# A change to a kernel

A Trainium2 kernel in Tile. Each change is traced through the code before it is run; then its result is given, and at the end why.

## The inputs

From the reference program:

~~~python
D_MODEL = 1024
BATCH = 1
SEQ = 1024
DEPTH = 1
W_BRANCH = D_MODEL
N_BRANCH = 3
POOL_WINDOWS = (2, 4, 8, 16)
N_POOL_GROUPS = len(POOL_WINDOWS)
POOL_GROUP = W_BRANCH // N_POOL_GROUPS
SHORT_CONV = 3
CONFORMER_CONV = 31
LN_EPS = 1e-5
ALPHA = (2 * DEPTH) ** 0.25
BETA = (8 * DEPTH) ** -0.25
SPLIT_SIZES = (
    W_BRANCH, W_BRANCH,
    W_BRANCH, W_BRANCH, W_BRANCH, W_BRANCH,
    W_BRANCH, W_BRANCH, W_BRANCH,
    N_BRANCH * D_MODEL,
)
IN_COLS = int(sum(SPLIT_SIZES))
SPLIT_IDX = [int(v) for v in np.cumsum(SPLIT_SIZES)[:-1]]
kernel_name = "gated_parallel_pool_shortconv_conformer_trunk"
_drawn_inputs = setup_inputs
def setup_inputs(seed: int = 0) -> dict:
    key = jax.random.key(seed)
    ks = jax.random.split(key, 20)
    L, D, W = DEPTH, D_MODEL, W_BRANCH
    n = lambda k, shp, s: jax.random.normal(k, shp, jnp.float32) * s
    return {
        "x": n(ks[0], (BATCH, SEQ, D), 1.0),
        "c": n(ks[1], (BATCH, D), 1.0),
        "w_ada": n(ks[2], (L, D, 3 * D), 0.5 * D ** -0.5),
        "b_ada": n(ks[3], (L, 3 * D), 0.02),
        "w_in": n(ks[4], (L, D, IN_COLS), D ** -0.5),
        "b_in": n(ks[5], (L, IN_COLS), 0.02),
        "pool_w": n(ks[6], (L, N_POOL_GROUPS, POOL_GROUP, POOL_GROUP), POOL_GROUP ** -0.5),
        "pool_scale": 1.0 + n(ks[7], (L, W), 0.1),
        "sc_w": n(ks[8], (L, SHORT_CONV, W), SHORT_CONV ** -0.5),
        "sc_b": n(ks[9], (L, W), 0.02),
        "cf_w": n(ks[10], (L, CONFORMER_CONV, W), CONFORMER_CONV ** -0.5),
        "cf_b": n(ks[11], (L, W), 0.02),
        "cf_ln_g": 1.0 + n(ks[12], (L, W), 0.05),
        "cf_ln_b": n(ks[13], (L, W), 0.02),
        "w_branch": n(ks[14], (L, N_BRANCH, W, D), BETA * W ** -0.5),
        "w_out": n(ks[15], (L, D, D), BETA * D ** -0.5),
        "ln_g": 1.0 + n(ks[16], (L, D), 0.05),
        "ln_b": n(ks[17], (L, D), 0.02),
    }
def setup_inputs(seed=0):
    import zlib
    import numpy as np
    out = dict(_drawn_inputs(seed))
    spreads = {}
    factors = {'b_ada': 8.0,
     'b_in': 8.0,
     'pool_scale': 8.0,
     'sc_b': 64.0,
     'cf_w': 2.97,
     'cf_b': 24.2,
     'cf_ln_g': 44.42,
     'cf_ln_b': 64.0,
     'ln_b': 2.881}
    for name, (base, spread) in spreads.items():
        noise = np.random.default_rng([zlib.crc32(name.encode()), seed]).standard_normal(out[name].shape)
        drawn = base * np.exp(spread * noise) if base else spread * noise
        out[name] = __import__('jax').numpy.asarray(drawn.astype(out[name].dtype))
    for name, factor in factors.items():
        out[name] = (out[name] * factor).astype(out[name].dtype)
    return out
~~~

## The kernel

This version passes the check below.

~~~python
from collections import deque
from contextlib import ExitStack
import concourse.bass as bass
import concourse.tile as tile
from concourse import mybir
from concourse._compat import with_exitstack
from concourse.masks import make_identity
F32 = mybir.dt.float32
F32R = mybir.dt.float32r
AF = mybir.ActivationFunctionType
ALU = mybir.AluOpType
PSUM = bass.MemoryType.PSUM
DRAM = bass.MemoryType.DRAM
P = 128
D = 1024
S = 1024
NT = D // P
HALF = 512
EPS = 1e-5
ALPHA = 2.0 ** 0.25
WINDOWS = (2, 4, 8, 16)
K31 = 31
BIG_SLOTS = 43
RAW_BUFS = 2
SPLIT_BUFS = 5
TAPS = 3
C_AV, C_AG, C_BB, C_BC, C_BH, C_BG, C_CA, C_CB, C_CG, C_M = (i * D for i in range(10))
@with_exitstack
def kernel_body(
    ctx: ExitStack,
    tc: tile.TileContext,
    x, c, w_ada, b_ada, w_in, b_in, pool_w, pool_scale, sc_w, sc_b,
    cf_w, cf_b, cf_ln_g, cf_ln_b, w_branch, w_out, ln_g, ln_b,
    out,
):
    nc = tc.nc
    x, out = x[0], out[0]
    w_ada, w_in, w_branch, w_out = w_ada[0], w_in[0], w_branch[0], w_out[0]
    const = ctx.enter_context(tc.tile_pool(name="const", bufs=1))
    big = ctx.enter_context(tc.tile_pool(name="big", bufs=BIG_SLOTS))
    wraw = ctx.enter_context(tc.tile_pool(name="wraw", bufs=RAW_BUFS))
    wspl = ctx.enter_context(tc.tile_pool(name="wspl", bufs=SPLIT_BUFS))
    small = ctx.enter_context(tc.tile_pool(name="small", bufs=4))
    ps_main = ctx.enter_context(tc.tile_pool(name="ps_main", bufs=3, space=PSUM))
    ps_misc = ctx.enter_context(tc.tile_pool(name="ps_misc", bufs=2, space=PSUM))
    dram = ctx.enter_context(tc.tile_pool(name="dram", bufs=1, space=DRAM))
    def slot(name, dt=F32):
        return big.tile([P, D], dt, tag="big", name=name)
    def main_ps(name):
        return ps_main.tile([P, D], F32, tag="main", name=name)
    def misc_ps(name):
        return ps_misc.tile([P, HALF], F32, tag="misc", name=name)
    def f32(ap):
        return ap.bitcast(F32)
    marks = {}
    def after(late, early):
        tc.add_manual_dep(
            late.ins, early.ins.name,
            mybir.DependencyInfo(mybir.DependencyClass.NoSync, mybir.DependencyReason.DATA),
            reason="slot order",
        )
        return late
    def split(hi, lo, src, mark=None):
        first = nc.scalar.activation(hi, src, AF.Identity)
        if mark is not None:
            after(first, mark)
        nc.vector.tensor_tensor(out=lo, in0=src, in1=f32(hi), op=ALU.subtract)
    def mm3(ps, wh, wl, rh, rl, start, stop):
        nc.tensor.matmul(ps, wl, rh, start=start, stop=False)
        nc.tensor.matmul(ps, wh, rl, start=False, stop=False)
        nc.tensor.matmul(ps, wh, rh, start=False, stop=stop)
    ident = const.tile([P, P], F32, name="ident")
    make_identity(nc, ident)
    ones = const.tile([P, P], F32, name="ones")
    nc.gpsimd.memset(ones, 1.0)
    mean_w = const.tile([P, P], F32, name="mean_w")
    nc.gpsimd.memset(mean_w, 1.0 / D)
    mean_r = const.tile([P, P], F32R, name="mean_r")
    nc.vector.tensor_copy(out=mean_r, in_=mean_w)
    neg_half = const.tile([P, NT], F32, name="neg_half")
    nc.gpsimd.memset(neg_half, -0.5)
    inv_cnt = const.tile([P, 16], F32, name="inv_cnt")
    for t in range(16):
        nc.gpsimd.memset(inv_cnt[:, t : t + 1], 1.0 / (t + 1))
    def rows_of(vec):
        return vec.rearrange("(r p) -> r p", p=P)
    def columns(name, parts, q, cols=None):
        n = sum(a.shape[0] for a in parts)
        rows = slot(f"{name}_rows")[:n, :P]
        at = 0
        for a in parts:
            q.dma_start(out=rows[at : at + a.shape[0], :], in_=a)
            at += a.shape[0]
        if cols is None:
            cols = const.tile([P, n], F32, name=name)
        ps = misc_ps(f"{name}_ps")
        nc.tensor.transpose(ps[:, :n], rows, ident[:n, :n])
        nc.vector.tensor_copy(out=cols, in_=ps[:, :n])
        return cols
    ada_cols = columns("ada_cols", [rows_of(c[0]), rows_of(b_ada[0][: 2 * D])], nc.scalar)
    c_sig = const.tile([P, NT], F32, name="c_sig")
    nc.scalar.activation(c_sig, ada_cols[:, :NT], AF.Sigmoid)
    c_act = const.tile([P, NT], F32, name="c_act")
    nc.vector.tensor_mul(c_act, ada_cols[:, :NT], c_sig)
    u_hi = [slot(f"uh{k}", F32R) for k in range(NT)]
    u_lo = [slot(f"ul{k}", F32R) for k in range(NT)]
    def rstd_of(name, var, n=1):
        r = small.tile([P, n], F32, tag=f"rstd{n}", name=name)
        nc.vector.tensor_scalar_add(r, var, EPS)
        nc.gpsimd.tensor_tensor(out=r, in0=r, in1=neg_half[:, :n], op=ALU.pow)
        return r
    def stats_of(name, t):
        st = small.tile([P, 2, 6], F32, tag="st", name=f"st_{name}")
        for h in range(2):
            nc.vector.bn_stats(out=st[:, h, :], in_=t[:, h * HALF : (h + 1) * HALF])
        mv = small.tile([P, 2], F32, tag="mv", name=f"mv_{name}")
        nc.vector.bn_aggr(out=mv, in_=st.rearrange("p a b -> p (a b)"))
        return mv
    xn = []
    def ln0(i):
        t = slot(f"x{i}")
        nc.sync.dma_start(out=t, in_=x[i * P : (i + 1) * P, :])
        mv = stats_of(f"x{i}", t)
        r = rstd_of(f"r{i}", mv[:, 1:2])
        nmr = small.tile([P, 1], F32, tag="nmr", name=f"nmr{i}")
        nc.vector.tensor_scalar(
            out=nmr, in0=mv[:, 0:1], scalar1=r, scalar2=-1.0, op0=ALU.mult, op1=ALU.mult
        )
        nc.scalar.activation(t, t, AF.Identity, bias=nmr, scale=r)
        xn.append(t)
    def ada_load(k):
        raw = []
        for s in range(2):
            lo = s * D + k * P
            t = slot(f"ada{s}_{k}").rearrange("p (k c) -> p k c", c=P)
            nc.sync.dma_start(out=t, in_=w_ada[:, lo : lo + P].rearrange("(k p) c -> p k c", p=P))
            raw.append(t)
        return raw
    def ada_mod(k, raw):
        ps = misc_ps(f"mod{k}")
        for s in range(2):
            acc = small.tile([P, P], F32, tag="acc", name=f"acc{k}_{s}", bufs=2)
            nc.scalar.activation(acc, raw[s][:, 0, :], AF.Identity, scale=c_act[:, 0:1])
            for kk in range(1, NT):
                nc.vector.scalar_tensor_tensor(
                    out=acc, in0=raw[s][:, kk, :], scalar=c_act[:, kk : kk + 1], in1=acc,
                    op0=ALU.mult, op1=ALU.add,
                )
            nc.tensor.matmul(ps[:, s : s + 1], acc, ones[:, 0:1], start=True, stop=True)
        mod = small.tile([P, 2], F32, tag="mod", name=f"mod{k}", bufs=8)
        b = ada_cols[:, NT:].rearrange("p (s k) -> p s k", s=2)[:, :, k]
        nc.vector.tensor_add(mod, ps[:, :2], b)
        nc.vector.tensor_scalar_add(mod[:, 1:2], mod[:, 1:2], 1.0)
        return mod
    def make_u(k, h, mod):
        ps = misc_ps(f"tr{k}_{h}")
        for i in range(4):
            nc.tensor.transpose(
                ps[:, i * P : (i + 1) * P], xn[4 * h + i][:, k * P : (k + 1) * P], ident
            )
        sl = slice(h * HALF, (h + 1) * HALF)
        t = slot(f"ut{k}_{h}")[:, :HALF]
        nc.scalar.activation(t, ps, AF.Identity, bias=mod[:, 0:1], scale=mod[:, 1:2])
        nc.vector.tensor_copy(out=u_hi[k][:, sl], in_=t)
        nc.vector.tensor_tensor(
            out=u_lo[k][:, sl], in0=t, in1=f32(u_hi[k][:, sl]), op=ALU.subtract
        )
    class Job:
        def __init__(self, name, src, rhs, after, run=None):
            self.name, self.src, self.rhs, self.after = name, src, rhs, after
            self.run_own = run
        def load(self):
            self.raw = wraw.tile([P, D], F32, tag="raw", name=f"raw_{self.name}")
            n = self.src.shape[0] // P
            width = n * self.src.shape[1]
            self.width = width
            nc.sync.dma_start(
                out=self.raw[:, :width].rearrange("p (k c) -> p k c", k=n),
                in_=self.src.rearrange("(k p) c -> p k c", p=P),
            )
        def split(self):
            self.w = []
            for at in range(0, self.width, HALF):
                w = wspl.tile([P, 2, HALF], F32R, tag="w", name=f"w_{self.name}_{at}")
                split(w[:, 0], w[:, 1], self.raw[:, at : at + HALF])
                self.w.append(w)
        def run(self):
            if self.run_own is not None:
                self.run_own(self.w)
                return
            ps = main_ps(f"ps_{self.name}")
            rh, rl = self.rhs()
            for k in range(NT):
                w, ks = self.w[k // 4], slice(k % 4 * P, (k % 4 + 1) * P)
                for h in range(2):
                    sl = slice(h * HALF, (h + 1) * HALF)
                    mm3(
                        ps[:, sl], w[:, 0, ks], w[:, 1, ks],
                        rh[k][:, sl], rl[k][:, sl], k == 0, k == NT - 1,
                    )
            self.after(ps)
    jobs = []
    def proj(col, after):
        jobs.append(
            Job(f"p{col}", w_in[:, col : col + P], lambda: (u_hi, u_lo), after)
        )
    def bias(col):
        return bin_cols[:, col // P : col // P + 1]
    def silu(name, ps, col):
        t = slot(name)
        nc.scalar.activation(t, ps, AF.Sigmoid, bias=bias(col))
        nc.vector.scalar_tensor_tensor(
            out=t, in0=ps, scalar=bias(col), in1=t, op0=ALU.add, op1=ALU.mult
        )
        return t
    def split_slots(name, src, mark=None):
        hi, lo = slot(f"{name}h", F32R), slot(f"{name}l", F32R)
        split(hi, lo, src, mark)
        return hi, lo
    conv_todo = deque()
    conv = {"n": 0, "sum": None}
    h_dram = [dram.tile([P, S], F32, name=f"h_dram{j}") for j in range(NT)]
    def c_pair(j):
        keep = {}
        def after_b(ps):
            col = C_CB + j * P
            keep["s"] = slot(f"cs{j}")
            nc.scalar.activation(keep["s"], ps, AF.Sigmoid, bias=bias(col))
        def after_a(ps):
            col = C_CA + j * P
            g = keep["s"]
            nc.vector.scalar_tensor_tensor(
                out=g, in0=ps, scalar=bias(col), in1=g, op0=ALU.add, op1=ALU.mult
            )
            conv_todo.append([j, g, None, 0])
        proj(C_CB + j * P, after_b)
        proj(C_CA + j * P, after_a)
    def conv_step(n):
        while n > 0 and conv_todo:
            item = conv_todo[0]
            j, g, h, s = item
            w = cfw_cols[:, (K31 - 1 - s) * NT + j : (K31 - 1 - s) * NT + j + 1]
            if s == 0:
                h = item[2] = slot(f"h{j}")
                nc.scalar.activation(h, g, AF.Identity, bias=vec("cf_b", j), scale=w)
            else:
                nc.vector.scalar_tensor_tensor(
                    out=h[:, s:], in0=g[:, : S - s], scalar=w, in1=h[:, s:],
                    op0=ALU.mult, op1=ALU.add,
                )
                n -= 1
            item[3] = s + 1
            if s == K31 - 1:
                conv_todo.popleft()
                if conv["sum"] is None:
                    conv["sum"] = slot("hsum")
                    nc.vector.tensor_copy(out=conv["sum"], in_=h)
                else:
                    nc.vector.tensor_add(conv["sum"], conv["sum"], h)
                nc.gpsimd.dma_start(out=h_dram[j], in_=h)
                conv["n"] += 1
    pooled, pps, y = {}, {}, {}
    def a_v(ct):
        col = C_AV + ct * P
        def after(ps):
            w = WINDOWS[ct // 2]
            v = slot(f"v{ct}")
            nc.scalar.activation(v, ps, AF.Identity, bias=bias(col))
            s, step = v, 1
            while step < w:
                n = slot(f"s{ct}_{step}")
                nc.scalar.copy(n[:, :step], s[:, :step])
                nc.vector.tensor_add(n[:, step:], s[:, step:], s[:, : S - step])
                s, step = n, 2 * step
            head = small.tile([P, 16], F32, tag="head", name=f"head{ct}", bufs=2)
            nc.vector.tensor_mul(head[:, : w - 1], s[:, : w - 1], inv_cnt[:, : w - 1])
            nc.vector.scalar_tensor_tensor(
                out=s, in0=s, scalar=1.0 / w, in1=v, op0=ALU.mult, op1=ALU.subtract
            )
            nc.vector.tensor_sub(s[:, : w - 1], head[:, : w - 1], v[:, : w - 1])
            pooled[ct] = split_slots(f"pool{ct}", s)
        proj(col, after)
    sg_a = {}
    def a_g(ct):
        col = C_AG + ct * P
        def after(ps):
            sg_a[ct] = silu(f"sga{ct}", ps, col)
        proj(col, after)
    def a_pool(g):
        def run(w):
            wv = w[0].rearrange("p s (i o) -> p s i o", i=2)
            for o in range(2):
                ct = 2 * g + o
                ps = main_ps(f"pool_ps{ct}")
                for i in range(2):
                    for h in range(2):
                        sl = slice(h * HALF, (h + 1) * HALF)
                        ph, pl = pooled[2 * g + i]
                        mm3(
                            ps[:, sl], wv[:, 0, i, o * P : (o + 1) * P],
                            wv[:, 1, i, o * P : (o + 1) * P], ph[:, sl], pl[:, sl], i == 0, i == 1,
                        )
                t = sg_a.pop(ct)
                nc.vector.scalar_tensor_tensor(
                    out=t, in0=ps, scalar=vec("pool_scale", ct), in1=t, op0=ALU.mult, op1=ALU.mult
                )
                y[ct] = split_slots(f"ya{ct}", t)
        jobs.append(Job(f"pool{g}", pool_w[0][g], None, None, run=run))
    def b_tile(ct):
        keep = {}
        def after_c(ps):
            keep["c"] = slot(f"bc{ct}")
            nc.scalar.activation(keep["c"], ps, AF.Identity, bias=bias(C_BC + ct * P))
        def after_h(ps):
            g = keep["c"]
            nc.vector.scalar_tensor_tensor(
                out=g, in0=ps, scalar=bias(C_BH + ct * P), in1=g, op0=ALU.add, op1=ALU.mult
            )
            a = keep["a"] = slot(f"ba{ct}")
            nc.scalar.activation(
                a, g, AF.Identity, bias=vec("sc_b", ct), scale=vec("sc_w", 2 * NT + ct)
            )
            for s in (1, 2):
                nc.vector.scalar_tensor_tensor(
                    out=a[:, s:], in0=g[:, : S - s], scalar=vec("sc_w", (2 - s) * NT + ct),
                    in1=a[:, s:], op0=ALU.mult, op1=ALU.add,
                )
        def after_b(ps):
            a = keep["a"]
            nc.vector.scalar_tensor_tensor(
                out=a, in0=ps, scalar=bias(C_BB + ct * P), in1=a, op0=ALU.add, op1=ALU.mult
            )
        def after_g(ps):
            a = keep["a"]
            t = silu(f"bg{ct}", ps, C_BG + ct * P)
            nc.vector.tensor_mul(t, t, a)
            y[ct] = split_slots(f"yb{ct}", t)
        proj(C_BC + ct * P, after_c)
        proj(C_BH + ct * P, after_h)
        proj(C_BB + ct * P, after_b)
        proj(C_BG + ct * P, after_g)
    def c_norm():
        while conv_todo:
            conv_step(K31)
        hs = conv["sum"]
        sh, sl_ = split_slots("hsum", hs, marks["z"])
        ps = main_ps("mean_ps")
        for h in range(2):
            sl = slice(h * HALF, (h + 1) * HALF)
            nc.tensor.matmul(ps[:, sl], mean_r, sl_[:, sl], start=True, stop=False)
            nc.tensor.matmul(ps[:, sl], mean_r, sh[:, sl], start=False, stop=True)
        mean = slot("mean")
        nc.scalar.copy(mean, ps)
        hs = []
        q = None
        for j in range(NT):
            t = slot(f"hc{j}")
            after(nc.sync.dma_start(out=t, in_=h_dram[j]), marks["z"])
            nc.vector.tensor_sub(t, t, mean)
            sq = slot(f"sq{j}")
            nc.scalar.activation(sq, t, AF.Square)
            if q is None:
                q = sq
            else:
                nc.vector.tensor_add(q, q, sq)
            hs.append(t)
        vps = misc_ps("var_ps")
        for i in range(NT):
            nc.tensor.matmul(
                vps[:, i : i + 1], q[:, i * P : (i + 1) * P], mean_w[:, 0:1], start=True, stop=True
            )
        r = rstd_of("c_rstd", vps[:, :NT], NT)
        ps = main_ps("rstd_ps")
        dgs = slot("diag")
        for i in range(NT):
            dg = dgs[:, i * P : (i + 1) * P]
            nc.vector.tensor_scalar_mul(dg, ident, r[:, i : i + 1])
            nc.tensor.matmul(ps[:, i * P : (i + 1) * P], ones, dg, start=True, stop=True)
        rb = slot("rstd_b")
        nc.scalar.copy(rb, ps)
        return hs, rb
    c_state = {}
    def c_g(ct):
        def after(ps):
            if ct == 0:
                c_state["h"], c_state["r"] = c_norm()
            hs, rb = c_state["h"], c_state["r"]
            sg = silu(f"cg{ct}", ps, C_CG + ct * P)
            n = hs[ct]
            nc.vector.tensor_mul(n, n, rb)
            s2 = slot(f"cw{ct}")
            lnb, lng = vec("cf_ln_b", ct), vec("cf_ln_g", ct)
            nc.scalar.activation(s2, n, AF.Sigmoid, bias=lnb, scale=lng)
            nc.scalar.activation(n, n, AF.Identity, bias=lnb, scale=lng)
            nc.vector.tensor_mul(n, n, s2)
            nc.vector.tensor_mul(n, n, sg)
            y[ct] = split_slots(f"yc{ct}", n)
        proj(C_CG + ct * P, after)
    m, m_hi, m_lo = {}, {}, {}
    def merge(b):
        gates = {}
        def gate(d):
            col = C_M + b * D + d * P
            def after(ps):
                gates[d] = slot(f"g{b}_{d}")
                marks["u_done"] = nc.scalar.activation(gates[d], ps, AF.Sigmoid, bias=bias(col))
            proj(col, after)
        def z(d):
            def after(ps):
                g = gates.pop(d)
                nc.vector.tensor_mul(g, ps, g)
                if b == 0:
                    m[d] = g
                    return
                marks["z"] = nc.vector.tensor_add(m[d], m[d], g)
            jobs.append(
                Job(
                    f"z{b}_{d}", w_branch[b][:, d * P : (d + 1) * P],
                    lambda: ([y[k][0] for k in range(NT)], [y[k][1] for k in range(NT)]), after,
                )
            )
        gate(0)
        gate(1)
        for d in range(NT):
            z(d)
            if d + 2 < NT:
                gate(d + 2)
    N_BRANCH = 3
    c_pair(0)
    for g in range(4):
        a_v(2 * g)
        a_v(2 * g + 1)
        a_g(2 * g)
        a_g(2 * g + 1)
        a_pool(g)
        if g % 2 == 1:
            c_pair((g + 1) // 2)
    n0 = len(jobs)
    merge(0)
    tail = jobs[n0:]
    del jobs[n0:]
    for i, job in enumerate(tail):
        jobs.append(job)
        if i == 7:
            c_pair(3)
    c_pair(4)
    for ct in range(NT):
        b_tile(ct)
        if ct in (2, 5, 7):
            c_pair({2: 5, 5: 6, 7: 7}[ct])
    merge(1)
    for ct in range(NT):
        c_g(ct)
    n_c = len(jobs)
    merge(2)
    jobs[0].load()
    mods = {}
    raws = {}
    for i in range(4):
        ln0(i)
    for k in range(NT):
        raws[k] = ada_load(k)
        if k < 4:
            ln0(4 + k)
        if k == 1:
            jobs[0].split()
            jobs[1].load()
        if k == 3:
            jobs[1].split()
            jobs[2].load()
        mods[k] = ada_mod(k, raws[k])
        make_u(k, 0, mods[k])
        if k >= 3:
            for kk in [k - 3] if k < NT - 1 else range(k - 3, NT):
                make_u(kk, 1, mods[kk])
    sh, sc = rows_of, None
    bin_cols = columns("bin_cols", [rows_of(b_in[0])], nc.gpsimd)
    names = [
        ("pool_scale", rows_of(pool_scale[0])),
        ("sc_w", sc_w[0].rearrange("j (r p) -> (j r) p", p=P)),
        ("sc_b", rows_of(sc_b[0])),
        ("cf_b", rows_of(cf_b[0])),
        ("cf_ln_g", rows_of(cf_ln_g[0])),
        ("cf_ln_b", rows_of(cf_ln_b[0])),
    ]
    vec_cols = columns("vec_cols", [a for _, a in names], nc.gpsimd)
    base, at = {}, 0
    for n, a in names:
        base[n] = at
        at += a.shape[0]
    def vec(n, i):
        return vec_cols[:, base[n] + i : base[n] + i + 1]
    cfw = cf_w[0].rearrange("j (r p) -> (j r) p", p=P)
    nr = K31 * NT // 2
    cfw_cols = const.tile([P, 2 * nr], F32, name="cfw_cols")
    for i in range(2):
        sl = slice(i * nr, (i + 1) * nr)
        columns(f"cfw{i}", [cfw[sl, :]], nc.gpsimd, cfw_cols[:, sl])
    final = {}
    gate_dram = dram.tile([1, D], F32, name="gate_dram")
    def gate_row(kk):
        raw = wraw.tile([P, D], F32, tag="raw", name=f"rawg{kk}")
        nc.sync.dma_start(out=raw, in_=w_ada[kk * P : (kk + 1) * P, 2 * D :])
        if kk == 0:
            final["acc"] = slot("gacc")
            nc.scalar.activation(final["acc"], raw, AF.Identity, scale=c_act[:, 0:1])
            return
        acc = final["acc"]
        nc.vector.scalar_tensor_tensor(
            out=acc, in0=raw, scalar=c_act[:, kk : kk + 1], in1=acc, op0=ALU.mult, op1=ALU.add
        )
        if kk == NT - 1:
            row = slot("gate_row")[0:1, :]
            nc.gpsimd.dma_start(out=row, in_=b_ada[0:1, 2 * D :])
            for h in range(2):
                sl = slice(h * HALF, (h + 1) * HALF)
                ps = misc_ps(f"gate_ps{h}")
                nc.tensor.matmul(ps[0:1, :], ones[:, 0:1], acc[:, sl], start=True, stop=True)
                nc.vector.tensor_add(row[:, sl], row[:, sl], ps[0:1, :])
            nc.gpsimd.dma_start(out=gate_dram, in_=row)
    wo = {}
    def gate_load():
        final["gate"] = slot("gate_b")
        after(nc.sync.dma_start(out=final["gate"], in_=gate_dram[0].partition_broadcast(P)), marks["u_done"])
    def wout_prep(k):
        raw = wraw.tile([P, D], F32, tag="raw", name=f"rawo{k}")
        after(nc.sync.dma_start(out=raw, in_=w_out[k * P : (k + 1) * P, :]), marks["u_done"])
        nc.vector.tensor_mul(raw, raw, final["gate"])
        wo[k] = split_slots(f"wo{k}", raw)
    for i in range(2):
        if not hasattr(jobs[i], "raw"):
            jobs[i].load()
        if not hasattr(jobs[i], "w"):
            jobs[i].split()
    n_jobs = len(jobs)
    for i, job in enumerate(jobs):
        if i + 2 < n_jobs and not hasattr(jobs[i + 2], "raw"):
            jobs[i + 2].load()
        if i + 1 < n_jobs and not hasattr(jobs[i + 1], "w"):
            jobs[i + 1].split()
        job.run()
        conv_step(TAPS)
        if 6 <= i < 6 + NT:
            gate_row(i - 6)
        if i == n_jobs - 3:
            gate_load()
            for d in range(NT - 2):
                m_hi[d], m_lo[d] = split_slots(f"m{d}", m[d])
        if i >= n_jobs - 2:
            d = i - n_jobs + NT
            m_hi[d], m_lo[d] = split_slots(f"m{d}", m[d])
        if i >= n_jobs - 3:
            for k in ((0, 1), (2, 3, 4), (5, 6, 7))[i - n_jobs + 3]:
                wout_prep(k)
    g_b, b_b = slot("ln_g_b"), slot("ln_b_b")
    after(nc.gpsimd.dma_start(out=g_b, in_=ln_g[0].partition_broadcast(P)), marks["z"])
    after(nc.gpsimd.dma_start(out=b_b, in_=ln_b[0].partition_broadcast(P)), marks["z"])
    for i in range(NT):
        ts_ = slice(i * P, (i + 1) * P)
        xt = slot(f"xr{i}")
        after(nc.sync.dma_start(out=xt, in_=x[ts_, :]), marks["z"])
        ps = main_ps(f"out_ps{i}")
        st = small.tile([P, 2, 6], F32, tag="st", name=f"st_o{i}")
        for h in range(2):
            sl = slice(h * HALF, (h + 1) * HALF)
            for k in range(NT):
                mm3(
                    ps[:, sl], m_hi[k][:, ts_], m_lo[k][:, ts_],
                    wo[k][0][:, sl], wo[k][1][:, sl], k == 0, k == NT - 1,
                )
            nc.vector.scalar_tensor_tensor(
                out=xt[:, sl], in0=xt[:, sl], scalar=ALPHA, in1=ps[:, sl], op0=ALU.mult, op1=ALU.add
            )
            nc.vector.bn_stats(out=st[:, h, :], in_=xt[:, sl])
        mv = small.tile([P, 2], F32, tag="mv", name=f"mv_o{i}")
        nc.vector.bn_aggr(out=mv, in_=st.rearrange("p a b -> p (a b)"))
        r = rstd_of(f"ro{i}", mv[:, 1:2])
        for h in range(2):
            sl = slice(h * HALF, (h + 1) * HALF)
            nc.vector.scalar_tensor_tensor(
                out=xt[:, sl], in0=xt[:, sl], scalar=mv[:, 0:1], in1=g_b[:, sl],
                op0=ALU.subtract, op1=ALU.mult,
            )
            nc.vector.scalar_tensor_tensor(
                out=xt[:, sl], in0=xt[:, sl], scalar=r, in1=b_b[:, sl], op0=ALU.mult, op1=ALU.add
            )
            nc.sync.dma_start(out=out[ts_, sl], in_=xt[:, sl])
_INS = [
    "x", "c", "w_ada", "b_ada", "w_in", "b_in", "pool_w", "pool_scale", "sc_w", "sc_b",
    "cf_w", "cf_b", "cf_ln_g", "cf_ln_b", "w_branch", "w_out", "ln_g", "ln_b",
]
_OUTS = [((1, S, D), "float32")]
def kernel(**inputs):
    import numpy as _np
    import concourse.bacc as _bacc
    import concourse.tile as _tile
    from concourse import mybir as _mybir
    from concourse.bass_utils import run_bass_kernel_spmd as _run
    nc = _bacc.Bacc("TRN2", target_bir_lowering=False, num_devices=1)
    arrays, args = {}, []
    for name in _INS:
        a = _np.ascontiguousarray(inputs[name])
        arrays[f"in_{name}_dram"] = a
        args.append(nc.dram_tensor(f"in_{name}_dram", a.shape, _mybir.dt.from_np(a.dtype), kind="ExternalInput").ap())
    for i, (shape, dtype) in enumerate(_OUTS):
        dt = _mybir.dt.from_np(_np.dtype(dtype))
        args.append(nc.dram_tensor(f"out_{i}_dram", shape, dt, kind="ExternalOutput").ap())
    with _tile.TileContext(nc) as tc:
        kernel_body(tc, *args)
    r = _run(nc, [arrays], core_ids=[0])
    return r.results[0]["out_0_dram"]
~~~

## The check

Each version is built for the chip and then run in the instruction-level simulator with its race detector on. The run must end, and the outputs must be finite and agree with the reference within bounds. A version can fail by a data race, a semaphore race, a deadlock, NaN or inf, wrong values, a read of memory that it has not written, or a refusal by the build. The simulator fills memory that was never written with NaN and refuses most reads of bytes that still belong to an earlier tile. Tile gives a tile its slot at its first write; tiles of one tag take their slots in the order in which the code first writes them, while other ready work may be reordered; a deadlock over slots is found when the kernel is built. The race detector takes semaphore waits and drains, with what follows from them, as order. Queue order serves between TensorE's matmuls and transposes, except in the row-tile case below; on another engine it does not order a compute instruction's write after an earlier compute instruction's read, whatever the distance. It also counts as data races, when nothing orders them, two engines on one PSUM bank and 32-partition quadrant, reads included; two matmuls from different row tiles of one tiling mode into one bank and quadrant; and two Pool instructions in which different Q7 cores both read or both write the same 16 partitions, the cores being counted from each operand's start partition. A wait on an engine's compute instruction covers its earlier compute instructions. Most reads of SBUF or PSUM bytes last written under another tensor's name are refused, padding included.

## Change 1, to the kernel above

~~~diff
--- before.py
+++ after.py
@@ -20,10 +20,15 @@
 ALPHA = 2.0 ** 0.25
 WINDOWS = (2, 4, 8, 16)
 K31 = 31
+def HI_ACT(k, h):
+    return True
 BIG_SLOTS = 43
 RAW_BUFS = 2
 SPLIT_BUFS = 5
-TAPS = 3
+TAPS = 4
+PAIR_EVERY = 6
+C_STAGE = 4
+C_YS = (0, 1, 1, 2, 3, 3, 4, 5)
 C_AV, C_AG, C_BB, C_BC, C_BH, C_BG, C_CA, C_CB, C_CG, C_M = (i * D for i in range(10))
 @with_exitstack
 def kernel_body(
@@ -60,10 +65,8 @@
             reason="slot order",
         )
         return late
-    def split(hi, lo, src, mark=None):
-        first = nc.scalar.activation(hi, src, AF.Identity)
-        if mark is not None:
-            after(first, mark)
+    def split(hi, lo, src):
+        nc.scalar.activation(hi, src, AF.Identity)
         nc.vector.tensor_tensor(out=lo, in0=src, in1=f32(hi), op=ALU.subtract)
     def mm3(ps, wh, wl, rh, rl, start, stop):
         nc.tensor.matmul(ps, wl, rh, start=start, stop=False)
@@ -102,8 +105,11 @@
     nc.scalar.activation(c_sig, ada_cols[:, :NT], AF.Sigmoid)
     c_act = const.tile([P, NT], F32, name="c_act")
     nc.vector.tensor_mul(c_act, ada_cols[:, :NT], c_sig)
+    ada_b = ada_cols[:, NT:]
+    nc.vector.tensor_scalar_add(ada_b[:, NT:], ada_b[:, NT:], 1.0)
     u_hi = [slot(f"uh{k}", F32R) for k in range(NT)]
-    u_lo = [slot(f"ul{k}", F32R) for k in range(NT)]
+    u_raw = [slot(f"ul{k}") for k in range(NT)]
+    u_lo = [t.bitcast(F32R) for t in u_raw]
     def rstd_of(name, var, n=1):
         r = small.tile([P, n], F32, tag=f"rstd{n}", name=name)
         nc.vector.tensor_scalar_add(r, var, EPS)
@@ -128,29 +134,31 @@
         )
         nc.scalar.activation(t, t, AF.Identity, bias=nmr, scale=r)
         xn.append(t)
+    ada_src = w_ada.rearrange("(k p) (s d) -> p s k d", p=P, s=3)
     def ada_load(k):
         raw = []
-        for s in range(2):
-            lo = s * D + k * P
-            t = slot(f"ada{s}_{k}").rearrange("p (k c) -> p k c", c=P)
-            nc.sync.dma_start(out=t, in_=w_ada[:, lo : lo + P].rearrange("(k p) c -> p k c", p=P))
-            raw.append(t)
+        for q in range(2):
+            t = slot(f"ada{q}_{k}").rearrange("p (s k c) -> p s k c", s=2, c=P)
+            for s in range(2):
+                nc.sync.dma_start(
+                    out=t[:, s], in_=ada_src[:, s, 4 * q : 4 * q + 4, k * P : (k + 1) * P]
+                )
+            raw += [t[:, :, i, :] for i in range(4)]
         return raw
     def ada_mod(k, raw):
         ps = misc_ps(f"mod{k}")
+        acc = small.tile([P, 2, P], F32, tag="acc", name=f"acc{k}", bufs=2)
+        nc.scalar.activation(acc, raw[0], AF.Identity, scale=c_act[:, 0:1])
+        for kk in range(1, NT):
+            nc.vector.scalar_tensor_tensor(
+                out=acc, in0=raw[kk], scalar=c_act[:, kk : kk + 1], in1=acc,
+                op0=ALU.mult, op1=ALU.add,
+            )
         for s in range(2):
-            acc = small.tile([P, P], F32, tag="acc", name=f"acc{k}_{s}", bufs=2)
-            nc.scalar.activation(acc, raw[s][:, 0, :], AF.Identity, scale=c_act[:, 0:1])
-            for kk in range(1, NT):
-                nc.vector.scalar_tensor_tensor(
-                    out=acc, in0=raw[s][:, kk, :], scalar=c_act[:, kk : kk + 1], in1=acc,
-                    op0=ALU.mult, op1=ALU.add,
-                )
-            nc.tensor.matmul(ps[:, s : s + 1], acc, ones[:, 0:1], start=True, stop=True)
+            nc.tensor.matmul(ps[:, s : s + 1], acc[:, s], ones[:, 0:1], start=True, stop=True)
         mod = small.tile([P, 2], F32, tag="mod", name=f"mod{k}", bufs=8)
-        b = ada_cols[:, NT:].rearrange("p (s k) -> p s k", s=2)[:, :, k]
+        b = ada_b.rearrange("p (s k) -> p s k", s=2)[:, :, k]
         nc.vector.tensor_add(mod, ps[:, :2], b)
-        nc.vector.tensor_scalar_add(mod[:, 1:2], mod[:, 1:2], 1.0)
         return mod
     def make_u(k, h, mod):
         ps = misc_ps(f"tr{k}_{h}")
@@ -159,18 +167,24 @@
                 ps[:, i * P : (i + 1) * P], xn[4 * h + i][:, k * P : (k + 1) * P], ident
             )
         sl = slice(h * HALF, (h + 1) * HALF)
-        t = slot(f"ut{k}_{h}")[:, :HALF]
-        nc.scalar.activation(t, ps, AF.Identity, bias=mod[:, 0:1], scale=mod[:, 1:2])
-        nc.vector.tensor_copy(out=u_hi[k][:, sl], in_=t)
+        nc.scalar.activation(u_raw[k][:, sl], ps, AF.Identity, bias=mod[:, 0:1], scale=mod[:, 1:2])
+        if HI_ACT(k, h):
+            nc.scalar.activation(u_hi[k][:, sl], u_raw[k][:, sl], AF.Identity)
+        else:
+            nc.vector.tensor_copy(out=u_hi[k][:, sl], in_=u_raw[k][:, sl])
         nc.vector.tensor_tensor(
-            out=u_lo[k][:, sl], in0=t, in1=f32(u_hi[k][:, sl]), op=ALU.subtract
+            out=u_lo[k][:, sl], in0=u_raw[k][:, sl], in1=f32(u_hi[k][:, sl]), op=ALU.subtract
         )
     class Job:
         def __init__(self, name, src, rhs, after, run=None):
             self.name, self.src, self.rhs, self.after = name, src, rhs, after
             self.run_own = run
-        def load(self):
-            self.raw = wraw.tile([P, D], F32, tag="raw", name=f"raw_{self.name}")
+        def load(self, first=False):
+            self.first = first
+            if first:
+                self.raw = slot(f"raw_{self.name}")
+            else:
+                self.raw = wraw.tile([P, D], F32, tag="raw", name=f"raw_{self.name}")
             n = self.src.shape[0] // P
             width = n * self.src.shape[1]
             self.width = width
@@ -181,24 +195,32 @@
         def split(self):
             self.w = []
             for at in range(0, self.width, HALF):
-                w = wspl.tile([P, 2, HALF], F32R, tag="w", name=f"w_{self.name}_{at}")
+                name = f"w_{self.name}_{at}"
+                if self.first:
+                    w = slot(name, F32R).rearrange("p (s c) -> p s c", s=2)
+                else:
+                    w = wspl.tile([P, 2, HALF], F32R, tag="w", name=name)
                 split(w[:, 0], w[:, 1], self.raw[:, at : at + HALF])
                 self.w.append(w)
+        def part(self, k, h):
+            if not hasattr(self, "ps"):
+                self.ps = main_ps(f"ps_{self.name}")
+            rh, rl = self.rhs()
+            w, ks = self.w[k // 4], slice(k % 4 * P, (k % 4 + 1) * P)
+            sl = slice(h * HALF, (h + 1) * HALF)
+            mm3(
+                self.ps[:, sl], w[:, 0, ks], w[:, 1, ks],
+                rh[k][:, sl], rl[k][:, sl], k == 0, k == NT - 1,
+            )
         def run(self):
             if self.run_own is not None:
                 self.run_own(self.w)
                 return
-            ps = main_ps(f"ps_{self.name}")
-            rh, rl = self.rhs()
-            for k in range(NT):
-                w, ks = self.w[k // 4], slice(k % 4 * P, (k % 4 + 1) * P)
-                for h in range(2):
-                    sl = slice(h * HALF, (h + 1) * HALF)
-                    mm3(
-                        ps[:, sl], w[:, 0, ks], w[:, 1, ks],
-                        rh[k][:, sl], rl[k][:, sl], k == 0, k == NT - 1,
-                    )
-            self.after(ps)
+            if not hasattr(self, "ps"):
+                for k in range(NT):
+                    for h in range(2):
+                        self.part(k, h)
+            self.after(self.ps)
     jobs = []
     def proj(col, after):
         jobs.append(
@@ -213,9 +235,9 @@
             out=t, in0=ps, scalar=bias(col), in1=t, op0=ALU.add, op1=ALU.mult
         )
         return t
-    def split_slots(name, src, mark=None):
-        hi, lo = slot(f"{name}h", F32R), slot(f"{name}l", F32R)
-        split(hi, lo, src, mark)
+    def split_slots(name, src):
+        hi, lo = slot(f"{name}h", F32R), src.bitcast(F32R)
+        split(hi, lo, src)
         return hi, lo
     conv_todo = deque()
     conv = {"n": 0, "sum": None}
@@ -259,6 +281,8 @@
                     nc.vector.tensor_add(conv["sum"], conv["sum"], h)
                 nc.gpsimd.dma_start(out=h_dram[j], in_=h)
                 conv["n"] += 1
+                if conv["n"] == NT:
+                    c_mean()
     pooled, pps, y = {}, {}, {}
     def a_v(ct):
         col = C_AV + ct * P
@@ -339,65 +363,61 @@
         proj(C_BH + ct * P, after_h)
         proj(C_BB + ct * P, after_b)
         proj(C_BG + ct * P, after_g)
-    def c_norm():
-        while conv_todo:
-            conv_step(K31)
-        hs = conv["sum"]
-        sh, sl_ = split_slots("hsum", hs, marks["z"])
+    c_state = {}
+    def c_mean():
+        sh, sl_ = split_slots("hsum", conv["sum"])
         ps = main_ps("mean_ps")
         for h in range(2):
             sl = slice(h * HALF, (h + 1) * HALF)
             nc.tensor.matmul(ps[:, sl], mean_r, sl_[:, sl], start=True, stop=False)
             nc.tensor.matmul(ps[:, sl], mean_r, sh[:, sl], start=False, stop=True)
-        mean = slot("mean")
-        nc.scalar.copy(mean, ps)
-        hs = []
-        q = None
-        for j in range(NT):
-            t = slot(f"hc{j}")
-            after(nc.sync.dma_start(out=t, in_=h_dram[j]), marks["z"])
-            nc.vector.tensor_sub(t, t, mean)
-            sq = slot(f"sq{j}")
-            nc.scalar.activation(sq, t, AF.Square)
-            if q is None:
-                q = sq
-            else:
-                nc.vector.tensor_add(q, q, sq)
-            hs.append(t)
+        c_state["mean"] = slot("mean")
+        nc.scalar.copy(c_state["mean"], ps)
+    def c_load(j):
+        t = slot(f"hc{j}")
+        after(nc.sync.dma_start(out=t, in_=h_dram[j]), marks["z"])
+        c_state[j] = t
+    def c_square(j):
+        t = c_state[j]
+        nc.vector.tensor_sub(t, t, c_state["mean"])
+        sq = slot(f"sq{j}")
+        nc.scalar.activation(sq, t, AF.Square)
+        if j == 0:
+            c_state["q"] = sq
+        else:
+            nc.vector.tensor_add(c_state["q"], c_state["q"], sq)
+    def c_rstd():
+        q = c_state["q"]
         vps = misc_ps("var_ps")
         for i in range(NT):
             nc.tensor.matmul(
                 vps[:, i : i + 1], q[:, i * P : (i + 1) * P], mean_w[:, 0:1], start=True, stop=True
             )
-        r = rstd_of("c_rstd", vps[:, :NT], NT)
+        c_state["rstd"] = rstd_of("c_rstd", vps[:, :NT], NT)
+    def c_spread():
         ps = main_ps("rstd_ps")
-        dgs = slot("diag")
         for i in range(NT):
-            dg = dgs[:, i * P : (i + 1) * P]
-            nc.vector.tensor_scalar_mul(dg, ident, r[:, i : i + 1])
+            dg = small.tile([P, 2, P], F32, tag="acc", name=f"diag{i}", bufs=2)[:, 0]
+            nc.vector.tensor_scalar_mul(dg, ident, c_state["rstd"][:, i : i + 1])
             nc.tensor.matmul(ps[:, i * P : (i + 1) * P], ones, dg, start=True, stop=True)
-        rb = slot("rstd_b")
-        nc.scalar.copy(rb, ps)
-        return hs, rb
-    c_state = {}
+        c_state["rb"] = slot("rstd_b")
+        nc.scalar.copy(c_state["rb"], ps)
+    def c_y(ct):
+        n = c_state[ct]
+        nc.vector.tensor_mul(n, n, c_state["rb"])
+        s2 = slot(f"cw{ct}")
+        lnb, lng = vec("cf_ln_b", ct), vec("cf_ln_g", ct)
+        nc.scalar.activation(s2, n, AF.Sigmoid, bias=lnb, scale=lng)
+        nc.scalar.activation(n, n, AF.Identity, bias=lnb, scale=lng)
+        nc.vector.tensor_mul(n, n, s2)
+        nc.vector.tensor_mul(n, n, c_state["sg", ct])
+        y[ct] = split_slots(f"yc{ct}", n)
     def c_g(ct):
         def after(ps):
-            if ct == 0:
-                c_state["h"], c_state["r"] = c_norm()
-            hs, rb = c_state["h"], c_state["r"]
-            sg = silu(f"cg{ct}", ps, C_CG + ct * P)
-            n = hs[ct]
-            nc.vector.tensor_mul(n, n, rb)
-            s2 = slot(f"cw{ct}")
-            lnb, lng = vec("cf_ln_b", ct), vec("cf_ln_g", ct)
-            nc.scalar.activation(s2, n, AF.Sigmoid, bias=lnb, scale=lng)
-            nc.scalar.activation(n, n, AF.Identity, bias=lnb, scale=lng)
-            nc.vector.tensor_mul(n, n, s2)
-            nc.vector.tensor_mul(n, n, sg)
-            y[ct] = split_slots(f"yc{ct}", n)
+            c_state["sg", ct] = silu(f"cg{ct}", ps, C_CG + ct * P)
         proj(C_CG + ct * P, after)
     m, m_hi, m_lo = {}, {}, {}
-    def merge(b):
+    def merge(b, AHEAD=2):
         gates = {}
         def gate(d):
             col = C_M + b * D + d * P
@@ -419,61 +439,77 @@
                     lambda: ([y[k][0] for k in range(NT)], [y[k][1] for k in range(NT)]), after,
                 )
             )
-        gate(0)
-        gate(1)
+        for d in range(AHEAD):
+            gate(d)
         for d in range(NT):
             z(d)
-            if d + 2 < NT:
-                gate(d + 2)
-    N_BRANCH = 3
+            if d + AHEAD < NT:
+                gate(d + AHEAD)
+    hooks = {}
+    def hook(i, f, *args):
+        hooks.setdefault(i, []).append((f, args))
     c_pair(0)
+    n_first = len(jobs)
     for g in range(4):
         a_v(2 * g)
         a_v(2 * g + 1)
         a_g(2 * g)
         a_g(2 * g + 1)
         a_pool(g)
-        if g % 2 == 1:
-            c_pair((g + 1) // 2)
-    n0 = len(jobs)
     merge(0)
-    tail = jobs[n0:]
-    del jobs[n0:]
-    for i, job in enumerate(tail):
-        jobs.append(job)
-        if i == 7:
-            c_pair(3)
-    c_pair(4)
     for ct in range(NT):
         b_tile(ct)
-        if ct in (2, 5, 7):
-            c_pair({2: 5, 5: 6, 7: 7}[ct])
+    rest = jobs[n_first:]
+    del jobs[n_first:]
+    j = 1
+    for i, job in enumerate(rest):
+        jobs.append(job)
+        if i % PAIR_EVERY == PAIR_EVERY - 1 and j < NT:
+            c_pair(j)
+            j += 1
+    assert j == NT
+    n_b = len(jobs)
     merge(1)
+    n_c = len(jobs)
     for ct in range(NT):
         c_g(ct)
-    n_c = len(jobs)
-    merge(2)
-    jobs[0].load()
-    mods = {}
-    raws = {}
+    merge(2, AHEAD=3)
+    for j in range(NT):
+        hook(n_c, c_load, j)
+        hook(n_c + j // 2, c_square, j)
+    hook(n_c + C_STAGE, c_rstd)
+    hook(n_c + C_STAGE + 1, c_spread)
+    for at, ct in zip(C_YS, range(NT)):
+        hook(n_c + C_STAGE + 1 + at, c_y, ct)
+    N_FIRST = 3
+    mods, raws, done = {}, {}, set()
+    def first_part(n, k):
+        if (n, k) not in done:
+            done.add((n, k))
+            for h in range(2):
+                jobs[n].part(k, h)
     for i in range(4):
         ln0(i)
+    raws[0] = ada_load(0)
+    for k in range(N_FIRST):
+        jobs[k].load(first=True)
+        if k < 2:
+            ln0(4 + 2 * k)
+            ln0(5 + 2 * k)
+        raws[k + 1] = ada_load(k + 1)
     for k in range(NT):
-        raws[k] = ada_load(k)
-        if k < 4:
-            ln0(4 + k)
-        if k == 1:
-            jobs[0].split()
-            jobs[1].load()
-        if k == 3:
-            jobs[1].split()
-            jobs[2].load()
+        if k + 1 < NT and k + 1 not in raws:
+            raws[k + 1] = ada_load(k + 1)
         mods[k] = ada_mod(k, raws[k])
-        make_u(k, 0, mods[k])
-        if k >= 3:
-            for kk in [k - 3] if k < NT - 1 else range(k - 3, NT):
-                make_u(kk, 1, mods[kk])
-    sh, sc = rows_of, None
+        for h in range(2):
+            make_u(k, h, mods[k])
+        if k < N_FIRST:
+            jobs[k].split()
+        for kk in range(k):
+            for n in range(min(k, N_FIRST)):
+                first_part(n, kk)
+    for n in range(N_FIRST):
+        first_part(n, NT - 1)
     bin_cols = columns("bin_cols", [rows_of(b_in[0])], nc.gpsimd)
     names = [
         ("pool_scale", rows_of(pool_scale[0])),
@@ -525,8 +561,8 @@
     def wout_prep(k):
         raw = wraw.tile([P, D], F32, tag="raw", name=f"rawo{k}")
         after(nc.sync.dma_start(out=raw, in_=w_out[k * P : (k + 1) * P, :]), marks["u_done"])
-        nc.vector.tensor_mul(raw, raw, final["gate"])
-        wo[k] = split_slots(f"wo{k}", raw)
+        wo[k] = slot(f"wo{k}h", F32R), slot(f"wo{k}l", F32R)
+        split(*wo[k], raw)
     for i in range(2):
         if not hasattr(jobs[i], "raw"):
             jobs[i].load()
@@ -540,6 +576,8 @@
             jobs[i + 1].split()
         job.run()
         conv_step(TAPS)
+        for f, args in hooks.get(i, ()):
+            f(*args)
         if 6 <= i < 6 + NT:
             gate_row(i - 6)
         if i == n_jobs - 3:
@@ -568,8 +606,10 @@
                     ps[:, sl], m_hi[k][:, ts_], m_lo[k][:, ts_],
                     wo[k][0][:, sl], wo[k][1][:, sl], k == 0, k == NT - 1,
                 )
-            nc.vector.scalar_tensor_tensor(
-                out=xt[:, sl], in0=xt[:, sl], scalar=ALPHA, in1=ps[:, sl], op0=ALU.mult, op1=ALU.add
+            t = slot(f"og{i}_{h}")[:, :HALF]
+            nc.vector.tensor_mul(t, ps[:, sl], final["gate"][:, sl])
+            nc.vector.scalar_tensor_tensor(
+                out=xt[:, sl], in0=xt[:, sl], scalar=ALPHA, in1=t, op0=ALU.mult, op1=ALU.add
             )
             nc.vector.bn_stats(out=st[:, h, :], in_=xt[:, sl])
         mv = small.tile([P, 2], F32, tag="mv", name=f"mv_o{i}")
~~~

### Trace

1. Diff, hunk by hunk.
 - Constants: `TAPS` 3→4; `PAIR_EVERY`, `C_STAGE`, `C_YS`, `HI_ACT` added. `BIG_SLOTS` stays 43.
 - `split`/`split_slots`: `mark` goes; `lo` becomes `src.bitcast(F32R)`, in place.
 - `ada_b` gets +1 on its second half; `u_lo` is a bitcast of `u_raw`.
 - `ada_load`/`ada_mod`: tiles `[P,2,4,128]`; `acc` grows to `[P,2,P]`.
 - `make_u`: writes `u_raw`, then `u_hi`, then `u_lo` in place.
 - `Job`: `load(first)`, `split` into tag "big" for first jobs, `part`.
 - `conv_step` calls `c_mean`; `c_norm` is cut into hooked pieces.
 - `merge(b, AHEAD)`; job order; hooks; prologue with `N_FIRST = 3`.
 - `wout_prep` drops the gate; the output loop adds `og` slots and multiplies by the gate.

2. SBUF total, since `acc` grows. Big 43×4096 = 176128; wraw 8192; wspl 5×4096 = 20480; sum 204800. Const: four 512 tiles, 32, 64, 96, 32, 32, 384, 256, 992, sum 3936. Small, with 32-byte rounding: rstd1 128, st 256, mv 128, nmr 128, acc 2048, mod 256, rstd8 128, head 128, sum 3200. The total is 211936 against about 212,800, so it fits by about 900 bytes.

3. Is any `src` read after being overwritten by `lo`? In `a_v`, `s` is last read by the split; in `b_tile`, `c_y` and `a_pool` the split is the last use; `m[d]` is not touched after its split. `lo` is elementwise on its own `in0`. Values stay right: hi + lo equals the source.

4. Ada layout: `raw += [t[:, :, i, :] for i in range(4)]` over q = 0, 1 yields kk = 0..7, each `[P,2,128]`, from rows `(k p)`. `ada_b[:, NT:]` is the scale half, so the removed +1 is moved and not lost.

5. Prologue matmuls. k=1 runs job 0 with kk=0; k=2 runs jobs 0 and 1 with kk ≤ 1; k=3 adds job 2 with kk = 0,1,2; k=7 reaches kk=6, then kk=7 follows. Each job is split at its own k, before its first part. Each `ps[:, sl]` is one bank, with `start` only at kk=0, so the six open groups (two halves of three jobs) sit in separate banks. The Trainium skill's page on PSUM says a `first_mm` clears its whole bank on the quadrants written; no two groups share one here. Main holds three tiles, and job 3 writes only after job 0's `after`. Big slots here: x 8, u up to 16, w 6, a few ada, under 43.

6. Job positions. Pair j's second job is index 8j+1: 1, 9, …, 57. Each conv item needs 30 counted taps and 8 jobs give 32, so there is no backlog. Pair 7 ends at job 64, and `c_mean` runs there. n_b = 84 and n_c = 100.

7. Does merge(0) overrun the slots? At gate 7 (job 45): u 16, y 16 (hi plus in-place lo), m and gates 8, pair 5's g and h 2, hsum 1, sum 43. No further big tile is first written before z7 ends the reads of y. The pool is exactly full, and progress is possible.

8. B phase and merge(1). At the last `b_tile`: u 16, m 8, y 14, mean 1, then at most two or three transients whose release precedes the next need. In merge(1): 16+8+16+mean 1 = 41 plus two gates = 43; gate 2 takes gate 0's slot after z0's add, which does not depend on gate 2.

9. Hook order at n_c. `c_load` needs `marks["z"]`, set in merge(1). `c_square` for 6,7 is at n_c+3, `c_rstd` at n_c+4, `c_spread` and `c_y(0)` at n_c+5 in that order. `c_y(7)` is at n_c+10, and merge(2)'s first z is at n_c+11 (three gates at n_c+8..10). Data order is sound.

10. Slots through the hooks. The base is u 16 (later gates still read it) and m 8 = 24. All eight `hc` tiles are first written at n_c and live on: finished ones as `lo`, others as `n`. `mean` goes after `c_square(7)`, `q` after `c_rstd`. `rb` lives until `c_y(7)`.
 - n_c+5: sg 0..5 = 6; 24+8+6+rb 1 = 39; s2 makes 40; after `c_y(0)`: sg 5, hi 1, 39.
 - n_c+6: sg6 makes 40; two `c_y` calls peak at 41, end 40.
 - n_c+7: sg7 makes 41; s2 42; ends 41 (sg 4, hi 4).
 - n_c+8: job is merge(2) `gate(0)`: 42; `c_y(4)` s2 43; ends 42; `c_y(5)` s2 43; ends 42 (sg 2, hi 6, gate 1).
 - n_c+9: job is `gate(1)`: 43. Its sum is 16+8+8+1+6+2+2 = 43. Then the hook runs `c_y(6)`, which does `s2 = slot(f"cw{ct}")` and writes it: a 44th tile.

11. Can any of the 43 be released before that write? `sg6` is read by `tensor_mul(n, n, c_state["sg", ct])`, after `tensor_mul(n, n, s2)`, which needs s2. `sg7`, `rb` and `hc7` wait for `c_y(7)`, whose s2 comes later in the tag's order. The six finished hi/lo pairs wait for merge(2)'s z jobs, which need y[6] and y[7]. Both gates wait for z0 and z1. `m` waits for those too. `u` waits for gates 2..7, and gate 2 first writes a slot after s2 in tag order. Every release depends on s2.

12. Could reordering help? `gate(1)`'s write precedes s2 in code, so s2 cannot take its slot first. Swapping other ready work frees nothing. The cycle is therefore certain.

13. Remaining places. merge(2) alone peaks at 40+3 = 43. At its tail, z5 is job n_jobs-3, so m[0..5] are complete for the split there and z6, z7 serve the rest. The output's gate multiply reads PSUM once and SBUF once, legal for VectorE.

14. Weighing. Values, bank use and space hold up; the one fault is a 44th "big" tile at `c_y(6)` with 43 slots, none releasable without it. Slot deadlocks are found while the kernel is built, so this should be met before any simulation. The forecast is a deadlock.

Verdict before the run: it deadlocks (chance of passing: 7 in 100).

### Result

The version deadlocked.

~~~text
DeadlockException: Deadlock detected!
Tile cw7_7683 (needed by I-7684, InstActivation from kernel.py::410) is waiting for a slot of tag 'big' of pool 'big' (bufs=43); all of that tag's slots are held by cg7_7466, g0_0_2475, g0_1_2538, g0_2_2663, g0_3_2915, g0_4_3040, g0_5_3165, g0_6_3417, g0_7_3542, g2_0_7535, g2_1_7612, g2_2_7680, hc0_6936, hc1_6941, hc2_6947, hc3_6949, hc4_6951, hc5_6953, hc6_6955, hc7_6957, uh0_120, uh1_121, uh2_122, uh3_123, uh4_124, uh5_125, uh6_126, uh7_127, ul0_128, ul1_129, ul2_130, ul3_131, ul4_132, ul5_133, ul6_134, ul7_135, yc0h_7328, yc1h_7397, yc2h_7406, yc3h_7475, yc4h_7543, yc5h_7552, yc6h_7620.
Tile raw_z2_3_7927 (needed by I-7928, InstDMACopy from kernel.py::191) is waiting for a slot of tag 'raw' of pool 'wraw' (bufs=2); all of that tag's slots are held by raw_p11904_7868, raw_z2_2_7809.
Tile w_z2_2_512_7873 (needed by I-7874, InstActivation from kernel.py::69) is waiting for a slot of tag 'w' of pool 'wspl' (bufs=5); all of that tag's slots are held by w_p11776_0_7811, w_p11776_512_7814, w_z2_0_512_7628, w_z2_1_512_7755, w_z2_2_0_7870.
Tile ps_p11776_7876 (needed by I-7877, InstMatmult from kernel.py::72) is waiting for a slot of tag 'main' of pool 'ps_main' (bufs=3); all of that tag's slots are held by ps_p11648_7758, ps_z2_0_7699, ps_z2_1_7817.
If the tiles on a line above must be live at the same time, raise bufs= for their tag or give some of them another tag.
  line 648, in kernel: with _tile.TileContext(nc) as tc:
~~~

## Trying a fix

Step 10 finds this shortage, one tile early: `rb` can be released before `cw6`, so `cw7_7683` waits on 43 holders, with `g2_2_7680` and `cg7_7466` among them. Finishing all `c_y` calls before `gate(1)` needs at most 43 slots, even without reordering; `C_YS` alone sets that.

~~~diff
--- before.py
+++ after.py
@@ -29,5 +29,5 @@
 PAIR_EVERY = 6
 C_STAGE = 4
-C_YS = (0, 1, 1, 2, 3, 3, 4, 5)
+C_YS = (0, 1, 1, 2, 3, 3, 3, 3)
 C_AV, C_AG, C_BB, C_BC, C_BH, C_BG, C_CA, C_CB, C_CG, C_M = (i * D for i in range(10))
 @with_exitstack
~~~

After `gate(0)` the live set is 16+8+8+1+8+1 = 42; each `cw` makes at most 43 and goes before its hi tile is written, which then replaces an `sg`. After `c_y(7)` the set is 41, so gates 1 and 2 make 43, and later gates reuse finished ones. All `sg` tiles exist by n_c+7. No space is added. The risk is a fault in the tail or in the values that the deadlock hid; the traced data order makes a pass likely. Chance of passing: 83 in 100.

The patched version was refused by the build.

~~~text
DOES NOT COMPILE: [INTERNAL_ERROR] [NCC_INLA001] Unhandled exception with message: === BIR verification failed ===
Reason: Instruction output is consumed by FP32r matmult I-352 but is not rounded to FP32r
Instruction: I-297
Opcode: Activation
Instruction Source: (Activation: I-297)Source Kernel "kernel:"File "kernel.py",line 170
Output index: 0
Argument AP:
Access Pattern: [[1024,128],[1,512]]
Offset: 0
Memory Location: {ul0_128}@SB<0,45024>(128x4096)#Internal DebugInfo: <ul0_128||[128, 1024]>
[cut]
~~~

### A second try, on top of the first

The first fault is gone: Tile built the kernel, and the compiler now shows a second fault that the deadlock hid. Activation I-297, line 170, writes `u_raw[k]` (`ul0_128`) as fp32. Matmul I-352 reads that tile through `u_lo`, its `F32R` bitcast. The subtraction later rounds those bytes, but the refusal shows that the earlier plain write counts as well. The change set this off with `u_lo = [t.bitcast(F32R) for t in u_raw]`. Rounding the activation's output instead would lose the part that `u_lo` must hold. A separate source tile and an `F32R` tile for the low half are needed. `src.bitcast(F32R)` in `split_slots` repeats the slip for pool, `ya`, `yb`, `yc`, `hsum` and `m`, so it needs the same cure.

~~~diff
--- before.py
+++ after.py
@@ -109,6 +109,5 @@
     nc.vector.tensor_scalar_add(ada_b[:, NT:], ada_b[:, NT:], 1.0)
     u_hi = [slot(f"uh{k}", F32R) for k in range(NT)]
-    u_raw = [slot(f"ul{k}") for k in range(NT)]
-    u_lo = [t.bitcast(F32R) for t in u_raw]
+    u_lo = [slot(f"ul{k}", F32R) for k in range(NT)]
     def rstd_of(name, var, n=1):
         r = small.tile([P, n], F32, tag=f"rstd{n}", name=name)
@@ -168,11 +167,12 @@
             )
         sl = slice(h * HALF, (h + 1) * HALF)
-        nc.scalar.activation(u_raw[k][:, sl], ps, AF.Identity, bias=mod[:, 0:1], scale=mod[:, 1:2])
+        t = slot(f"ut{k}_{h}")[:, :HALF]
+        nc.scalar.activation(t, ps, AF.Identity, bias=mod[:, 0:1], scale=mod[:, 1:2])
         if HI_ACT(k, h):
-            nc.scalar.activation(u_hi[k][:, sl], u_raw[k][:, sl], AF.Identity)
+            nc.scalar.activation(u_hi[k][:, sl], t, AF.Identity)
         else:
-            nc.vector.tensor_copy(out=u_hi[k][:, sl], in_=u_raw[k][:, sl])
+            nc.vector.tensor_copy(out=u_hi[k][:, sl], in_=t)
         nc.vector.tensor_tensor(
-            out=u_lo[k][:, sl], in0=u_raw[k][:, sl], in1=f32(u_hi[k][:, sl]), op=ALU.subtract
+            out=u_lo[k][:, sl], in0=t, in1=f32(u_hi[k][:, sl]), op=ALU.subtract
         )
     class Job:
@@ -237,5 +237,5 @@
         return t
     def split_slots(name, src):
-        hi, lo = slot(f"{name}h", F32R), src.bitcast(F32R)
+        hi, lo = slot(f"{name}h", F32R), slot(f"{name}l", F32R)
         split(hi, lo, src)
         return hi, lo
~~~

Every tile that an FP32r matmul reads is now written only as `F32R`. The source is freed after each split, so lasting counts stay the same and one extra slot is held briefly. In `c_y`, `cw` and `sg` are free before both halves are live, so the peak stays 43; `b_tile(7)` reaches 42, and the last `wout_prep` calls again reach 43. The risk is a miscounted slot or a fault that shows only in the simulator. Chance of passing: 84 in 100.

The patched version passed the check.

The run confirms that the slots suffice and that the checker accepts the separate `F32R` low halves; on a chip it was not run. The patch cures both faults, giving up the in-place low halves and `c_y` spread up to n_c+10. The second try's "the last `wout_prep` calls again reach 43" is false: in code order the 43 are reached at `wout_prep(4)`, and before the last three calls z7 has ended the reads of y. No run tested `split_slots` apart from `make_u`, so its own need is unproven.

## Why change 1 failed

Two rules decide. Slots of one tag are granted in code order of first writes, by the check's statement, so a release that needs a later tile of that tag cannot free the slot for it. Here a third gate of `merge(2, AHEAD=3)` came before the last `c_y`. Before the change, `c_g` built each `sg` and its y together, and every y was finished before `merge(2)` wrote a gate, so no kept `sg` tiles met gates.

The second rule is the compiler's, by its message: an output that an FP32r matmul consumes has to be rounded to FP32r. A later rounded write over the same tile does not excuse an earlier plain activation. Before the change, `make_u` took a plain `ut` tile and `split_slots` took an own low tile, so no plain write touched an operand of an FP32r matmul. The first fault hid the second, since Tile stopped before the compiler saw the instructions.

On a chip. The build stops while the instructions are being ordered, so no program exists and nothing reaches a chip.

The trace in hindsight. Steps 10 to 12 came close: a full "big" tag in the `c_y` hooks, met at build, but placed one call early.

Step 11, "`rb` ... wait for `c_y(7)`, whose s2 comes later": false. The last read of `rb` is `nc.vector.tensor_mul(n, n, c_state["rb"])`, ahead of `s2` and needing no new slot. Step 12, "Swapping other ready work frees nothing": false, since that multiply can run early. The holders list has `yc6h` and no `rstd_b`, so `cw6` was granted. Step 10's "a 44th tile", step 11's "Every release depends on s2", step 12's "The cycle is therefore certain" and step 14's "a 44th "big" tile at `c_y(6)`" fall with it.

Step 14, "the one fault", is false too. Steps 1 and 3 saw the in-place `lo` and tested its values, but not the rounding that the compiler asks of an output that an FP32r matmul consumes.

The first try's run settles the slot doubts in steps 5, 7 and 8 for the in-place tiles, and the last run does so for the separate ones. Step 2's 211936 bytes recounts correctly.

To carry over. When tiles that live until a later job are added to a shared tag, count holders at each first write in code order, but first release every tile whose remaining readers need no further slot, since those may run early. Before reusing a plain tile as an FP32r operand, check every write to it, not only the last.
